# A change to a kernel

A Trainium2 kernel in raw Bass. Each change is traced through the code before it is run; then its result is given, and at the end why.

## The inputs

From the reference program:

~~~python
D_MODEL = 1024
BATCH = 1
SEQ = 1024
DEPTH = 1
HEAD_DIM = 64
BLOCK = 128
NEG_INF = -1e30
A_HEADS = 8
A_KV_HEADS = 2
A_WINDOW = 128
B_HEADS = 8
B_PATTERNS = ((128, 1), (512, 4), (2048, 16))
C_HEADS = 8
IDX_HEADS = 4
IDX_DIM = 64
TOPK_MAX = 256
D_HEADS = 8
N_BRANCH = 4
BRANCH_WIDTH = 8 * HEAD_DIM
N_ALIBI_HEADS = A_HEADS + B_HEADS + C_HEADS
D_FF = 2816
CONV_WIDTH = 3
LN_EPS = 1e-5
DEEPNORM_ALPHA = (2 * DEPTH) ** 0.25
DEEPNORM_BETA = (8 * DEPTH) ** -0.25
IN_SPLIT_SIZES = (
    A_HEADS * HEAD_DIM, A_KV_HEADS * HEAD_DIM, A_KV_HEADS * HEAD_DIM,
    B_HEADS * HEAD_DIM, B_HEADS * HEAD_DIM, B_HEADS * HEAD_DIM,
    C_HEADS * HEAD_DIM, HEAD_DIM, HEAD_DIM, IDX_HEADS * IDX_DIM, IDX_DIM, IDX_HEADS,
    D_HEADS * HEAD_DIM, D_HEADS * HEAD_DIM, D_HEADS * HEAD_DIM, D_HEADS,
)
IN_WIDTH = sum(IN_SPLIT_SIZES)
kernel_name = "hybrid_gated_parallel_mixer_deepnorm"
_drawn_inputs = setup_inputs
def setup_inputs(seed: int = 0) -> dict:
    key = jax.random.key(seed)
    ks = jax.random.split(key, 17)
    nrm = lambda k, shape, scale: jax.random.normal(k, shape, jnp.float32) * scale
    return {
        "x": nrm(ks[0], (BATCH, SEQ, D_MODEL), 1.0),
        "w_in": nrm(ks[1], (DEPTH, D_MODEL, IN_WIDTH), D_MODEL ** -0.5),
        "b_forget": jnp.linspace(1.0, 6.0, D_HEADS, dtype=jnp.float32)[None] + nrm(ks[2], (DEPTH, D_HEADS), 0.1),
        "sinks": nrm(ks[3], (DEPTH, A_HEADS), 0.5),
        "w_branch": nrm(ks[4], (DEPTH, N_BRANCH, BRANCH_WIDTH, D_MODEL), BRANCH_WIDTH ** -0.5),
        "w_gate": nrm(ks[5], (DEPTH, D_MODEL, N_BRANCH * D_MODEL), D_MODEL ** -0.5),
        "b_gate": nrm(ks[6], (DEPTH, N_BRANCH * D_MODEL), 0.1),
        "w_out": nrm(ks[7], (DEPTH, D_MODEL, D_MODEL), DEEPNORM_BETA * D_MODEL ** -0.5),
        "ln1_g": 1.0 + nrm(ks[8], (DEPTH, D_MODEL), 0.02),
        "ln1_b": nrm(ks[9], (DEPTH, D_MODEL), 0.02),
        "w_up": nrm(ks[10], (DEPTH, D_MODEL, D_FF), D_MODEL ** -0.5),
        "w_ffn_gate": nrm(ks[11], (DEPTH, D_MODEL, D_FF), D_MODEL ** -0.5),
        "conv_w": nrm(ks[12], (DEPTH, CONV_WIDTH, D_FF), CONV_WIDTH ** -0.5),
        "conv_b": nrm(ks[13], (DEPTH, D_FF), 0.02),
        "w_down": nrm(ks[14], (DEPTH, D_FF, D_MODEL), DEEPNORM_BETA * D_FF ** -0.5),
        "ln2_g": 1.0 + nrm(ks[15], (DEPTH, D_MODEL), 0.02),
        "ln2_b": nrm(ks[16], (DEPTH, D_MODEL), 0.02),
    }
def setup_inputs(seed=0):
    import zlib
    import numpy as np
    out = dict(_drawn_inputs(seed))
    spreads = {}
    factors = {'sinks': 6.62,
     'b_gate': 7.101,
     'ln1_g': 2.854,
     'ln1_b': 2.708,
     'conv_b': 8.0,
     'ln2_g': 2.863,
     'ln2_b': 2.858}
    for name, (base, spread) in spreads.items():
        noise = np.random.default_rng([zlib.crc32(name.encode()), seed]).standard_normal(out[name].shape)
        drawn = base * np.exp(spread * noise) if base else spread * noise
        out[name] = jnp.asarray(drawn.astype(out[name].dtype))
    for name, factor in factors.items():
        out[name] = (out[name] * factor).astype(out[name].dtype)
    return out
~~~

## The kernel

This version passes the check below. Parts that the changes do not touch are left out, as marked.

~~~python
import itertools
import math
from contextlib import ExitStack
import numpy as np
import concourse.bass as bass
from concourse import mybir
F32 = mybir.dt.float32
F32R = mybir.dt.float32r
BF16 = mybir.dt.bfloat16
U32 = mybir.dt.uint32
U8 = mybir.dt.uint8
ALU = mybir.AluOpType
ACT = mybir.ActivationFunctionType
P = 128
D_MODEL = 1024
SEQ = 1024
NTOK = SEQ // P
NKT = D_MODEL // P
HALF = 512
HD = 64
HEADS = 8
# ... lines 22 to 32 left out
A, B, C, D = range(4)
# ... lines 34 to 44 left out
F_AT = P - HEADS
# ... lines 46 to 197 left out
def steps():
    out = [("x",), ("ik_f_iw",), ("iq", 0), ("iq", 1), ("iw",), ("scores",), ("gates",)]
    for nb, br in enumerate(BRANCH_ORDER):
        out += [("q", br, 0), ("k", br, 0)] if br == B else [("heads", br)]
        out += [("v_c",)] if br == C else [("v", br, 0)]
        out += [("attn", br, pr) for pr in range(PAIRS)]
# ... lines 204 to 213 left out
PRODUCTS = products(NFF)
AT = {np_: q for q, np_ in enumerate(PRODUCTS)}
# ... lines 216 to 222 left out
OP_AHEAD = 6
# ... lines 224 to 245 left out
def build_layer(nc, x, w_in, b_forget, sinks, w_branch, w_gate, b_gate, w_out, ln1_g, ln1_b,
# ... lines 247 to 253 left out
    with ctx:
# ... lines 255 to 274 left out
        prob = sb("prob", [P, 3, SEQ], F32, mixer)
# ... lines 276 to 331 left out
        obank2 = ctx.enter_context(nc.psum_tensor("obank2", [P, 1024], F32))
# ... lines 333 to 336 left out
        c_dram = nc.dram_tensor("c_forget", [HEADS, SEQ], F32, kind="Internal").ap()
# ... lines 338 to 342 left out
        forget_set = sem("forget_set")
# ... lines 344 to 377 left out
        turned = sem("turned")
# ... lines 379 to 381 left out
        t_made = sem("t_made")
# ... lines 383 to 420 left out
        act_part = sem("act_part")
# ... lines 422 to 429 left out
        c_stored = sem("c_stored")
# ... lines 431 to 450 left out
        staged = prob[:, 2, :]
# ... lines 452 to 465 left out
        def prob_slot(br, u):
            k, w = u // 2 % PROB_SLOTS, u % 2
            if br == A:
                at = BANDED_PLACE * (2 * k + w) + 2 * P - units_of(A, 0)[u][4]
                return prob[:, :, :].rearrange("p r x -> p (r x)")[:, at:BANDED_PLACE * (2 * k + w + 1)]
            if k == 0:
                return prob[:, 1 - w, :]
            if k == 1 and w == 1:
                return prob[:, 2, :]
# ... lines 475 to 502 left out
        def ring_sources(step):
            kind = step[0]
            win = w_in[0]
            if kind == "iq":
                return [(w_tile(win, IQ + P * step[1], P), NKT, P, None)]
            if kind == "ik_f_iw":
                return [((w_tile(win, IK, 96), w_tile(win, IN_WIDTH - 32, 32)), NKT, P, None)]
            if kind in ("q", "k", "v"):
                col = {"q": Q_COL, "k": K_COL, "v": V_COL}[kind][step[1]]
                return [(w_tile(win, col + P * step[2], P), NKT, P, None)]
            if kind == "attn" and step[2] < PAIRS - 1:
                br, pr = step[1], step[2] + 1
                gate = [(w_tile(w_gate[0], br * D_MODEL + (gates_of(br) + pr - 1) * P, P), NKT, P, None)] if br == C and pr else []
                return [src for k in (("k", "q", "v") if br in (B, D) else ("q",)) for src in ring_sources((k, br, pr))
                        ] + gate
            if kind == "scores":
                return [(w_tile(w_gate[0], br * D_MODEL + dt * P, P), NKT, P, None) for br, dt in FILLER_GATES]
            if kind == "merge":
                br = step[1]
                res = [(w_tile(w_gate[0], br * D_MODEL, P), NKT, P, None)]
                for i in range(NKT // 2):
                    res.append((w_tile(w_branch[0, br], 2 * i * P, 2 * P, O_TILES), O_TILES, 2 * P, None))
                    if br == FINAL and i >= 2:
                        res += [wo_source(k) for k in (2 * i - 4, 2 * i - 3)]
                return res
            if kind == "outproj":
                return [wo_source(k) for k in range(4, NKT)]
            return []
# ... lines 531 to 533 left out
        for step in STEPS:
            ring_at[step] = len(ring_list)
            for source in ring_sources(step):
# ... lines 537 to 541 left out
        for g, (dram, *_rest) in enumerate(source for step in STEPS for source in ring_sources(step)):
# ... lines 543 to 591 left out
        def gate_raw_of(n):
            tile = prob if n % 2 else w_raw
# ... lines 594 to 598 left out
            return b[:, half_cols(1)] if p == 4 else gate_sums[:, SUM_OF[p], :]
        def gate_bias_of(br, dt):
            return gate_bias[:, br * NKT + dt:br * NKT + dt + 1]
        def tile_weights(tile):
            if tile not in HEAD_TILES:
                return w_tile(w_gate[0], tile[0] * D_MODEL + tile[1] * P, P)
            what, br = tile
            return w_tile(w_in[0], Q_COL[br] if what == "q" else CK if br == C else K_COL[br], P)
        def tile_kept(tile):
            return heads_dram[HEAD_TILES.index(tile)] if tile in HEAD_TILES else gates_dram[tile]
        def first_head(what):
            return o_t[:, 0 if what == "q" else 1, :]
        def placed_first(br, part):
            return 3 * (BRANCH_ORDER.index(br) - 1) + part
        gate_out = [o_t[:, 2, :], o_t[:, 3, :]]
        merge_places = (pair[0], chunk2, pair[1], obank2)
        def merge_at(br):
            return NKT * BRANCH_ORDER.index(br)
        def gate_place(br, dt):
            if br == FINAL:
                return dt % 2 if dt >= 4 else dt
            return dt if dt < GATE_HOMES else dt - 2
        def gate_home(br, dt):
            at = gate_place(br, dt)
            if at < 2:
                return prob[:, at, :]
# ... lines 625 to 631 stand in the diff
        def h_slot(n):
            return h_in[:, n // 4 % 2, n % 4, 0:HALF]
        def h_parts(n):
            s = n % H_OPS
            if s >= 8:
                return [h_more[:, s - 8, part, :] for part in range(2)]
            return [both[:, 4 + s, 0:HALF] if s < 4 else both[:, s - 4, HALF:SEQ] for both in (act_hi, act_lo)]
        down_places = ((pair[1][:, half_cols(0)], pair[1][:, half_cols(1)], chunk[0], chunk[1]),
                       (pair[0][:, half_cols(0)], pair[0][:, half_cols(1)], obank[0], obank[1]))
        def down_reads(i, t):
            return sum(len(DN_ADDED[p]) for p in DN_PRODUCTS[:i + 1])
        def down_released(n):
            i, k = n // KFF, n % KFF
            return (down_full[3], i + 1) if k == KFF - 1 else (down_used, n - i + 1)
        def down_weights(n):
            s = n % DN_SLOTS
            if s < 4:
                return dn_hi[:, s, :], dn_lo[:, s, :]
            both = (dn_more, dn_last)[s // 4 - 1]
            at = (s + 2 * (s < 8)) % 4
            return both[:, at, 0, :], both[:, at, 1, :]
        def summed_tile(n):
            if n == LAST:
                return [w_sum[:, 0:2, :], w_sum[:, 2:4, :]]
            if n == LAST - 1:
                return [tile[:, 0, :].rearrange("p (s x) -> p s x", s=2) for tile in (gate_raw, up_raw)]
            return [dn_sums[:, 0:2, :], dn_sums[:, 2:4, :]]
        @block.tensor
        def _(pe):
# ... lines 661 to 762 left out
            def scores(br, pr, u):
# ... lines 764 to 768 left out
            def attention(br, pr, filler, later_filler):
# ... lines 770 to 817 left out
                if (br, pr) == (C, 0):
                    fill(FIRST_C[0])
                    pe.wait_ge(first_placed, placed_first(br, 1))
                    scores(br, pr, 0)
                    scores(br, pr, 1)
                    fill(FIRST_C[1])
                if pr == 0:
                    scores(br, pr, 2)
                    scores(br, pr, 3)
# ... lines 827 to 836 left out
                for g in range(len(stream) + 2):
                    j, c = stream[g] if g < len(stream) else (NGROUPS, 1)
                    fill_at(g, 0)
                    for p, u in asked(br, pr, g):
# ... lines 841 to 846 left out
                        scores(br, p, u)
# ... lines 848 to 883 left out
            for at, step in enumerate(STEPS):
# ... lines 885 to 924 left out
                elif kind == "v":
# ... lines 926 to 930 left out
                    scores(step[1], step[2], 0)
                    for _part in range(2 if step[1] == B else 1):
                        next(tile)
                    scores(step[1], step[2], 1)
# ... lines 935 to 942 left out
                elif kind == "scores":
# ... lines 944 to 998 left out
                elif kind == "attn":
# ... lines 1000 to 1164 left out
        def _(sp):
            ring = Tally()
            def load_weights(source):
                dram, kt, cols, _k = source
                g = ring.next() - 1
                if g >= 2:
                    sp.wait_ge(lo_ready, g - 1)
                at = 0
                for view in dram if isinstance(dram, tuple) else (dram,):
                    width = view.shape[-1]
                    sp.dma_start(ring_view(w_raw, g, kt, cols)[:, :, at:at + width], view
                                 ).then_inc(raw_loaded[g % 2], 16)
                    at += width
# ... lines 1178 to 1244 left out
                sp.wait_ge(h_ready, n + 1)
                sp.dma_start(h_dram[n * P:(n + 1) * P, :], gelu_s[:, n % 2, :]).then_inc(h_stored[n % 2], 16)
            def load_h(n):
                p, k = DN_PRODUCTS[n // KFF], n % KFF
                if n >= H_SLOTS:
                    sp.wait_ge(split_done, DOWN_SPLITS + n - H_SLOTS + 1)
                if p in (1, 2, 3):
                    row = k + (p != 1) * KFF
                    sp.wait_ge(h_stored[row % 2], 16 * (row // 2 + 1))
                    src = h_dram[row * P:(row + 1) * P, half_cols(p == 3)]
                else:
                    sp.wait_ge(sums_stored[(KFF + k) % 2][DN_SUM[p] // 2], 16 * ((KFF + k) // 2 + 1))
                    src = down_dram[KFF + k, :, half_cols(DN_SUM[p])]
                sp.dma_start(h_slot(n), src).then_inc(h_loaded[n % H_SLOTS], 16)
            sp.wait_ge(x_loaded[0], 16)
            load_weights(ring_sources(STEPS[1])[0])
            for t in range(4, NTOK):
                sp.dma_start(mid[:, t, :], x[0, t * P:(t + 1) * P, :]).then_inc(x_loaded[t], 16)
                if t == 4:
                    load_weights(ring_sources(STEPS[2])[0])
            def forget_bias(h):
                if h == 0:
                    sp.wait_ge(c_stored, 16)
                sp.wait_ge(bias_used, h + 1)
                sp.dma_start((bias, dist)[h % 2][:, :], c_dram[h].partition_broadcast(P)
                             ).then_inc(c_bias[h % 2], 16)
# ... lines 1271 to 1278 stand in the diff
                    for source in ring_sources(("v", step[1], 0)) if step[1] != C else ():
                        load_weights(source)
                    load_heads(step[1])
                    if step[1] == D:
# ... lines 1283 to 1292 stand in the diff
                        for dt in {3: range(1, 4), 4: (4,)}.get(n, ()) if step[1] == FINAL else {3: range(1, 6)}.get(n, ()):
                            load_gate_tile(step[1], dt)
                    load_weights(source)
                if step[0] == "gates":
                    for k in range(2):
                        sp.wait_ge(lo_ready, ring_at["gates",] - 1 + k)
                        load_gate_raw(0, k)
                        if k == 0:
                            sp.wait_ge(filler_taken, 1)
                            sp.dma_start(gates_dram[FILLER_GATES[0]], bias).then_inc(filler_stored[0], 16)
                    sp.wait_ge(pair_free[0], score_uses[0])
                    for k in range(2):
                        load_gate_raw(1, k)
                    for n in range(NGATE):
                        if n < NGATE - 2:
                            sp.wait_ge(gate_op_lo, GATE_AT[n, 4] + 1)
                            for k in range(2):
                                load_gate_raw(n + 2, k)
                        elif n == NGATE - 2:
                            sp.wait_ge(gate_op_lo, GATE_AT[n, 4] + 1)
                            load_weights(*ring_sources(("q", B, 0)))
                            load_weights(*ring_sources(("k", B, 0)))
                        for k in range(2):
                            sp.wait_ge(gate_made[k], n + 1)
                            sp.dma_start(tile_kept(GATE_TILES[2 * n + k]), gate_out[k]).then_inc(gate_stored[k], 16)
                if step == ("attn", B, 0):
                    sp.dma_start(convb[:, :], conv_b[0].rearrange("(c p) -> p c", p=P),
# ... lines 1320 to 1323 left out
                if step[0] == "attn" and step[1] == D:
# ... lines 1325 to 1341 left out
                if step[0] == "up":
                    sp.wait_ge(t_lo, 16)
                    load_sum_inputs(0)
                    for n in range(NFF):
                        if n + 2 < NFF:
                            sp.wait_ge(op_lo, AT[n, 4] + 1)
                            load_up(n + 2)
                            load_gate(n + 2)
                        if n == LAST:
                            sp.wait_ge(product_done, AT[LAST, 1] + 1)
# ... lines 1352 to 1392 left out
        def _(act):
# ... lines 1394 to 1409 left out
            def ahead():
                if ring.n < len(ring_list):
                    split_weights()
# ... lines 1413 to 1425 left out
            def operands(last):
                while ops.n <= min(last, len(PRODUCTS) - 1):
                    q = ops.next() - 1
                    n, p = PRODUCTS[q]
                    if p in (1, 2):
                        act.wait_ge(up_loaded[n % 2], 16 * (n // 2 + 1))
                    elif p == 4:
                        act.wait_ge(gate_loaded[n % 2], 16 * (n // 2 + 1))
                    else:
                        act.wait_ge(sums_made, 4 * n + SUM_OF[p] + 1)
                    if q >= OP_SLOTS:
                        act.wait_ge(product_done, q - OP_SLOTS + 1)
                    nc.scalar.activation(operand(q, 0), operand_source(n, p), ACT.Copy).then_inc(op_hi, 1)
# ... lines 1439 to 1471 left out
            def take_first(n):
                act.wait_ge(product_done, AT[n, 1] + 1)
# ... lines 1474 to 1485 left out
            def split_down(n):
# ... lines 1487 to 1489 left out
                elif n >= 4:
                    act.wait_ge(product_done, len(PRODUCTS) if n >= 6 else AT[LAST, 1] + 1)
# ... lines 1492 to 1495 left out
            def split_h(n):
                if n >= H_OPS:
                    act.wait_ge(*down_released(n - H_OPS))
                elif n in (0, 4, 8):
                    act.wait_ge(product_done, AT[LAST, (2, 5, 4)[n // 4]] + 1)
# ... lines 1501 to 1548 left out
            def attention(br, pr):
# ... lines 1550 to 1577 left out
                for g in range(len(stream) + 3):
# ... lines 1579 to 1590 left out
                    if splits_at(br, pr, g):
                        ahead()
# ... lines 1593 to 1601 left out
            def first_heads(br):
# ... lines 1603 to 1607 left out
                if br != C:
                    first_half(br, 1)
                    ahead()
# ... lines 1611 to 1617 left out
                if br == D:
                    act.wait_ge(merge_free, merge_at(B) + NKT)
                    spill(NKT - 1)
            pt_released = released_chunks()
            for t in range(4):
                act.dma_start(mid[:, t, :], x[0, t * P:(t + 1) * P, :]).then_inc(x_loaded[t], 16)
            for step in STEPS:
                kind = step[0]
                if kind == "x":
                    for n in range(2 * NTOK):
                        t, c = n // 2, n % 2
                        act.wait_ge(x_turned, n + 1)
                        part(act_hi[:, 4 * c:4 * c + 4, t * P:(t + 1) * P],
                             x_bank(n).rearrange("p (k t) -> p k t", k=4))
                        if n == 13:
                            act.wait_ge(forget_set, 1)
                            act.dma_start(forget[F_AT:P, :], b_forget[0].rearrange("(h a) -> h a", a=1)
                                          ).then_inc(params_loaded, 16)
                            act.dma_start(sink[:, :], sinks[0].partition_broadcast(P)).then_inc(params_loaded, 16)
                        if n == 7:
                            split_weights(2)
                    act.wait_ge(x_taken, 2 * NTOK)
                    for p in X_SUMS[:2]:
                        for k in range(4):
                            x_sums_hi(p, k)
                elif kind == "iq":
# ... lines 1644 to 1650 stand in the diff
                    src = pair_in(step[1] in (B, D))
                    for e in range(2):
                        q_hi(step[1], step[2], e, src[e * HD:(e + 1) * HD, :])
                    ahead()
                elif kind == "k":
                    src = pair_in(step[1] == A)
                    for e in range(2):
                        k_hi(e, src[e * HD:(e + 1) * HD, :])
                    ahead()
                elif kind == "heads":
                    first_heads(step[1])
                    if step[1] != C:
                        other_heads(step[1])
                elif kind == "ik_f_iw":
                    src = pair_in(0)
                    ahead()
                    act.wait_ge(rows_staged, 1)
                    for r in range(2):
                        part(ik_hi[r * HD:(r + 1) * HD, :], src[0:HD, :])
                    rows = F_ROWS
                    act.wait_ge(x_taken, 3 * NTOK)
                    for k in range(4):
                        x_sums_hi(7, k)
                    act.wait_ge(vec_part, vparts.next())
                    nc.scalar.activation(prob[rows, 0, :], prob[rows, 0, :], ACT.Exp, scale=-1.0
                                         ).then_inc(act_step, 1)
                    act.wait_ge(act_step, 1)
                    part(prob[rows, 0, :], prob[rows, 0, :], ACT.Ln, bias=1.0)
# ... lines 1679 to 1689 left out
                elif kind == "scores":
                    banks = Tally()
                    for unit, (i, h) in enumerate(IDX_UNITS):
                        tiles[0].next()
                        if unit < 2:
                            act.wait_ge(c_stored, 16)
                        else:
                            act.wait_ge(pair_free[0], tiles[0].n - 2)
                        for (s, m), bank in zip(pieces((i + 1) * P), IDX_BANKS[unit]):
# ... lines 1699 to 1702 left out
                            nc.scalar.activation(prob[:, unit % 2, s:s + m], pair[0][:, bank * HALF:bank * HALF + m],
# ... lines 1704 to 1708 left out
                        elif unit == LAST_EARLY_SPLIT:
                            ahead()
                elif kind == "gates":
# ... lines 1712 to 1715 left out
                    for q, (n, p) in enumerate(GATE_PRODUCTS):
                        gate_operands(3 if p == 1 and n < 2 else q + OP_AHEAD)
                        if n == NGATE - 1 and p in (5, 7):
                            ahead()
# ... lines 1720 to 1745 left out
                elif kind == "attn":
                    attention(step[1], step[2])
                elif kind == "osplit":
                    at_merge = ring_at["merge", step[1], step[1] == BRANCH_ORDER[0]]
                    while ring.n <= at_merge + 1:
                        ahead()
# ... lines 1752 to 1756 left out
                    while ring.n <= at_merge + 2:
                        ahead()
                elif kind == "merge":
# ... lines 1760 to 1769 left out
                    for dt in range(2, NKT):
                        while ring.n <= ring_at[step] + (FINAL_WEIGHTS if br == FINAL else MERGE_WEIGHTS).get(dt, 0):
                            ahead()
# ... lines 1773 to 1783 left out
                                     bias=gate_bias_of(br, dt))
                        if br == B and dt - 3 in SPILLED:
                            act.wait_ge(merge_free, merge_at(B) + dt - 2)
                            spill(dt - 3)
                    if br == FINAL:
                        while ring.n <= ring_at["outproj",]:
                            ahead()
                        merged_hi(NKT - 2)
                        ahead()
                        merged_hi(NKT - 1)
                    if br == B:
                        for t in SPILLED:
                            if NKT - 4 < t < NKT - 1:
                                act.wait_ge(merge_free, merge_at(B) + t + 1)
                                spill(t)
                elif kind == "outproj":
                    for _tile in range(2):
                        ahead()
                    def x1_hi(row):
                        j, second = row // 2, row % 2
                        for c in range(second, 2):
                            act.wait_ge(turned, 2 * row + c + 1)
                            part(token_block(3 if second else 1 + c, 0, j),
                                 (obank if second else chunk)[c].rearrange("p (k t) -> p k t", k=4))
                        if not second:
                            act.wait_ge(b_ready, 3 * j + 1)
                            if j:
                                act.wait_ge(t_lo, 4 * j)
                            nc.scalar.activation(t_sum[:, 0, :], chunk[0], ACT.Copy).then_inc(t_base, 1)
                        else:
                            if j == 0:
                                act.wait_ge(lo_ready, len(ring_list))
                            else:
                                act.wait_ge(t_lo, 4 * j)
                                act.wait_ge(x1_stored[row - 3], 16)
                                act.wait_ge(x1_stored[row - 2], 16)
                            for i, p in enumerate((6, 5, 7, 4)):
                                act.wait_ge(t_made, 4 * j + T_MADE[p])
                                nc.scalar.activation(token_block(p, 0, j), t_source(p, row), ACT.Copy
                                                     ).then_inc(t_hi, 1)
                    for row in range(NTOK):
                        tiles[(row + 1) % 2].next()
                        if row >= 1:
                            x1_hi(row - 1)
                        if row == NTOK - 1:
                            take_first(0)
                        ln_root(row, 1)
                        if row in (5, 6):
                            operands(2 * row - 9)
                    take_first(1)
                    operands(AT[0, 5])
                    x1_hi(NTOK - 1)
                elif kind == "up":
                    for q in range(2, len(PRODUCTS)):
                        n, p = PRODUCTS[q]
                        operands(q + OP_AHEAD)
                        if p == 1:
                            take_first(n)
                            gelu(n - 1)
                        elif p == 7:
                            act.wait_ge(product_done, AT[n, 2] + 1)
                            if n >= 1:
                                act.wait_ge(conv_done, n)
                            nc.scalar.activation(up_s[:, 0:HALF], product_place(n, 2), ACT.Copy
                                                 ).then_inc(second_taken, 1)
                        elif p == 3:
                            if n == LAST:
                                split_h(0)
                                split_h(1)
                            if n == 0:
                                act.wait_ge(late_params, 16 * (2 + NCONV))
                            act.wait_ge(second_taken, n + 1)
                            act.wait_ge(combined, 5 * n + COMBINED[3])
                            if n >= 1:
                                act.wait_ge(h_ready, n)
                            nc.scalar.activation(conv_s[:, :], up_s[:, :], ACT.Identity, scale=convw[:, 2, n:n + 1],
                                                 bias=convb[:, n:n + 1]).then_inc(conv_set, 1)
                        elif p == 4:
                            if n == LAST:
                                for m in range(2, 6):
# ... lines 1864 to 1890 left out
        def _(pool):
# ... lines 1892 to 1904 left out
            def operands(last):
                while ops.n <= min(last, len(PRODUCTS) - 1):
                    q = ops.next() - 1
                    pool.wait_ge(op_hi, q + 1)
                    nc.gpsimd.tensor_tensor(operand(q, 1), operand_source(*PRODUCTS[q]), operand(q, 0).bitcast(F32),
                                            ALU.subtract).then_inc(op_lo, 1)
# ... lines 1911 to 1981 left out
            for step in STEPS:
                needed += len(ring_sources(step))
                if step[0] in ("x", "ik_f_iw", "iq", "iw", "scores"):
# ... lines 1985 to 2014 left out
                elif step[0] == "heads":
                    pass
                elif step[0] == "attn":
                    br, pr = step[1], step[2]
                    if (br, pr) == (C, 0):
                        normalise(br, 0)
                    if pr == 0:
                        normalise(br, 1)
                    if (br, pr) == (C, 0):
                        pool.wait_ge(merge_free, merge_at(A) + NKT)
                        nc.gpsimd.tensor_tensor(mid[:, NKT - 1, :], mid[:, NKT - 1, :], gate_home(A, NKT - 1), ALU.add
                                                ).then_inc(sum_done, 1)
                    for g in range(len(chunk_stream(br)) + 2):
                        for of_pair, u in asked(br, pr, g):
                            if u % 2 == 1:
                                normalise(br, u // 2, of_pair)
                        if br == A and pr < PAIRS - 1 and g == 4:
                            make_bias(pr + 1)
                        if splits_at(br, pr, g):
                            split_weights()
                else:
                    split_weights(min(needed + (1 if step[0] in ("v", "v_c") else 2), len(ring_list)) - ring.n)
                    if step[0] == "v":
                        normalise(step[1], 0)
                    if step == ("osplit", D):
                        pool.wait_ge(bias_used, 2 + HEADS)
# ... lines 2041 to 2051 stand in the diff
                        if j >= 1:
                            operands(2 * j - 1)
                if step[0] == "up":
                    for q in range(len(PRODUCTS)):
                        operands(q)
                if step[0] == "down":
                    for n in range(NDOWN):
                        split_down(n)
        @block.vector
        def _(dve):
            chunks, obanks, parts, own_steps = Tally(), Tally(), Tally(), Tally()
            tiles, halves, pts, exps_done, keys = (Tally(), Tally()), Tally(), Tally(), Tally(), Tally()
            def own(ins):
                ins.then_inc(vec_step, 1)
                dve.wait_ge(vec_step, own_steps.next())
            def signal(k=1):
                return nc.vector.memset(stat[:, 62 + k:63 + k], 0.0)
            def pair_in(k):
                dve.wait_ge(pair_full[k], tiles[k].next())
                return pair[k]
            def half_in(h):
                dve.wait_ge(half_full, halves.next())
                return pair[1][:, half_cols(h)]
            def chunk_in():
                c = chunks.next() - 1
                dve.wait_ge(chunk_full, c + 1)
                return chunk[c % 2]
            def act_wrote():
                dve.wait_ge(act_part, parts.next())
            def forget_sums():
                rows = F_ROWS
                z, az, ones = prob[rows, 1, :], prob[rows, 0, :], bias[rows, :]
# ... lines 2084 to 2087 left out
                act_wrote()
                own(nc.vector.scalar_tensor_tensor(z, z, 0.0, az, ALU.min, ALU.subtract))
            def forget_scan():
                z, az, ones = prob[F_ROWS, 1, :], prob[F_ROWS, 0, :], bias[F_ROWS, :]
                nc.vector.tensor_tensor_scan(az, ones, z, 0.0, ALU.mult, ALU.add).then_inc(forget_set, 1)
# ... lines 2093 to 2136 left out
            def topk_distances():
# ... lines 2138 to 2140 left out
                for i in range(FIRST_TOPK, NTOK):
                    n, b = (i + 1) * P, i - FIRST_TOPK
                    s = score[:, SC_OFF[i]:SC_OFF[i] + n]
                    equal, rank = prob[:, 2, 0:n], bias[:, 0:n]
# ... lines 2145 to 2210 left out
            def q_lo(br, pr, e, src, cols=slice(0, SEQ)):
                act_wrote()
# ... lines 2213 to 2258 left out
            def attention(br, pr):
                stream = chunk_stream(br)
                def pt(j, c):
# ... lines 2262 to 2264 left out
                    act_wrote()
# ... lines 2266 to 2268 left out
                def outputs(j):
                    e, m = groups(br)[j]
                    o = obanks.next() - 1
                    act_wrote()
# ... lines 2273 to 2337 left out
            def lo_part(dst, src, hi, waits=1):
                for _ in range(waits):
                    act_wrote()
# ... lines 2341 to 2357 left out
            def ln_inverse(t, which):
                act_wrote()
# ... lines 2360 to 2376 left out
            def operand_sums():
                for n in range(NFF):
# ... lines 2379 to 2386 left out
                    if n == LAST:
                        dve.wait_ge(op_lo, AT[LAST, 3] + 1)
# ... lines 2389 to 2391 left out
                    if n == LAST - 1:
                        dve.wait_ge(op_lo, AT[n, 4] + 1)
# ... lines 2394 to 2416 left out
            def weight_sums(last):
                while summed.n <= min(last, len(PRODUCTS) - 1):
                    q = summed.next() - 1
                    n, p = PRODUCTS[q]
                    if p not in (6, 7, 3):
                        continue
                    up, gate = up_raw[:, n % 2, :], gate_raw[:, n % 2, :]
                    a1, a2, b1, b2 = up[:, 0:HALF], up[:, HALF:SEQ], gate[:, 0:HALF], gate[:, HALF:SEQ]
                    s5, s6, s7, s3 = (w_sum[:, k, :] for k in range(4))
                    if n >= 1:
                        dve.wait_ge(op_lo, AT[n - 1, {6: 5}.get(p, p)] + 1)
                    if p == 6:
                        if n >= 1:
                            dve.wait_ge(sums_made, 4 * n)
                        dve.wait_ge(up_loaded[n % 2], 16 * (n // 2 + 1))
                        dve.wait_ge(gate_loaded[n % 2], 16 * (n // 2 + 1))
                        minus(s5, b1, b2, ALU.add).then_inc(sums_made, 1)
                        dve.wait_ge(sums_made, 4 * n + 1)
                        minus(s6, s5, a1).then_inc(sums_made, 1)
                    elif p == 7:
                        minus(s7, a1, b1).then_inc(sums_made, 1)
                    else:
                        dve.wait_ge(sums_made, 4 * n + 2)
                        minus(s3, a2, s6).then_inc(sums_made, 1)
# ... lines 2441 to 2482 left out
            nc.vector.memset(forget[F_ROWS, :], 0.0).then_inc(forget_set, 1)
            own(nc.vector.memset(bias[F_ROWS, :], 1.0))
            for step in STEPS:
# ... lines 2486 to 2526 left out
                elif kind == "iq":
                    k = 1 - step[1]
                    src = pair_in(k)
                    for e in range(2):
                        act_wrote()
                        last = nc.vector.scalar_tensor_tensor(
# ... lines 2533 to 2577 left out
                elif kind == "scores":
                    for i in range(FIRST_TOPK, NTOK):
                        n = (i + 1) * P
                        s = score[:, SC_OFF[i]:SC_OFF[i] + n]
                        for h in range(IDX_HEADS):
# ... lines 2583 to 2585 left out
                            r = prob[:, unit % 2, 0:n]
# ... lines 2587 to 2625 left out
                elif kind == "attn":
# ... lines 2627 to 2630 left out
                elif kind == "merge":
# ... lines 2632 to 2634 left out
                    if br != FINAL:
                        distances = MERGE_ROWS[br] * DISTANCE_PARTS - MERGE_PARTS[br][0]
                        topk_parts(MERGE_PARTS[br][0])
                    if br == A:
                        own(nc.vector.tensor_copy(dist_a[:], dist[:, SEQ - 2 * P:SEQ]))
                    for dt in range(NKT if br == FINAL else NKT - 1):
                        if br == FINAL and dt >= gates_of(br):
                            act_wrote()
                        gated(br, dt)
                        if br != FINAL and distances > 0:
                            topk_parts(min(MERGE_PARTS[br][1], distances))
                            distances -= MERGE_PARTS[br][1]
                            if br == B and distances <= 0:
                                signal().then_inc(bias_used, 2)
                        if br == FINAL and dt >= 1:
                            merged_lo(dt - 1)
                    if br == FINAL:
                        merged_lo(NKT - 1)
                elif kind == "outproj":
                    def token_sums(row):
                        j = row // 2
                        c2, e1, e2 = chunk[1], obank[0], obank[1]
                        s6, s5, s7, s4 = (t_source(p, row) for p in (6, 5, 7, 4))
                        dve.wait_ge(x1_stored[row - 1], 16)
                        dve.wait_ge(turned, 2 * row + 2)
                        if j:
# ... lines 2661 to 2669 stand in the diff
                        dve.wait_ge(t_made, 4 * j + 2)
                        minus(s7, s6, s7).then_inc(t_made, 1)
                        minus(s4, c2, s6).then_inc(t_made, 1)
                        dve.wait_ge(t_made, 4 * j + 4)
                        signal().then_inc(turned_free, 1)
                    def split_x1(row):
                        if row % 2 == 1:
                            token_sums(row)
                            return
                        for c in range(2):
                            dve.wait_ge(turned, 2 * row + c + 1)
                            lo_part(token_block(1 + c, 1, row // 2), chunk[c].rearrange("p (k t) -> p k t", k=4),
                                    token_block(1 + c, 0, row // 2)).then_inc(b_ready, 1)
                    dve.wait_ge(ln_loaded, 32)
                    for row, t in enumerate(ROWS):
                        if row == NTOK - 1:
                            split_x1(row - 1)
                        src = pair_in((row + 1) % 2)
                        dve.wait_ge(x_loaded[t], 32)
                        nc.vector.scalar_tensor_tensor(mid[:, row, :], mid[:, row, :], ALPHA, src[:, :],
                                                       ALU.mult, ALU.add).then_inc(pair_free[(row + 1) % 2], 1)
                        if 1 <= row < NTOK - 1:
                            split_x1(row - 1)
                        dve.wait_ge(pair_free[(row + 1) % 2], tiles[(row + 1) % 2].n)
                        layer_norm(row, 1).then_inc(x1_ready, 1)
                    weight_sums(AT[0, 6])
                    split_x1(NTOK - 1)
                    weight_sums(AT[0, 3])
                elif kind == "up":
                    def combine(n, p, dst, a, b, after=0):
                        dve.wait_ge(product_done, AT[n, p] + 1)
                        if after:
                            dve.wait_ge(combined, 5 * n + after)
                        minus(dst, a, b, ALU.add).then_inc(combined, 1)
                    def gated_h(n):
                        dve.wait_ge(gelu_done, n + 1)
                        dve.wait_ge(combined, 5 * n + COMBINED[4])
                        minus(gelu_s[:, n % 2, :], gelu_s[:, n % 2, :], gate_s[:, :], ALU.mult).then_inc(h_ready, 1)
                    for q in range(4, len(PRODUCTS)):
                        n, p = PRODUCTS[q]
                        first, place = first_s[:, n % 2, :], product_place(n, p)
                        if p == 6:
                            dve.wait_ge(first_taken, n + 1)
# ... lines 2713 to 2721 stand in the diff
                        elif p == 5:
                            if n >= 1:
                                dve.wait_ge(h_ready, n)
                            combine(n, p, gate_s[:, HALF:SEQ], first, place)
                        elif p == 7:
                            combine(n, p, gate_s[:, HALF:SEQ], gate_s[:, HALF:SEQ], place, COMBINED[5])
                        elif p == 3:
                            combine(n, p, up_s[:, HALF:SEQ], up_s[:, HALF:SEQ], place, COMBINED[6])
                            if n == LAST:
                                split_h(0)
                                split_h(1)
                        elif p == 4:
                            combine(n, p, gate_s[:, 0:HALF], first, place)
                            if n == LAST:
                                split_h(2)
                                split_h(3)
                            dve.wait_ge(conv_set, n + 1)
                            for back in (1, 2):
                                ins = nc.vector.scalar_tensor_tensor(
                                    conv_s[:, back:SEQ], up_s[:, 0:SEQ - back],
                                    convw[:, NCONV - 1 - back, n:n + 1], conv_s[:, back:SEQ], ALU.mult, ALU.add)
# ... lines 2743 to 2749 stand in the diff
                    split_h(4)
                    split_h(5)
                    gated_h(LAST)
                elif kind == "down":
                    def add_product(i, t):
                        p = DN_PRODUCTS[i]
                        place = down_places[DN_PLACE[p]][t]
                        dve.wait_ge(down_full[t], i + 1)
                        for tokens_half, s in DN_ADDED[p]:
                            row = mid[:, 4 * tokens_half + t, half_cols(s)]
                            if (p, (tokens_half, s)) in DN_FIRST:
                                dve.wait_ge(x_loaded[4 * tokens_half + t], 48)
                                nc.vector.scalar_tensor_tensor(row, row, ALPHA, place, ALU.mult, ALU.add
                                                               ).then_inc(down_free[t], 1)
                            else:
                                minus(row, row, place, ALU.add).then_inc(down_free[t], 1)
                    def added(t):
                        dve.wait_ge(down_free[t], adds[t])
                    adds = [0] * 4
                    for _step in range(4):
                        next(summing)
                    for n in range(6, H_OPS):
                        split_h(n)
                    for n in range(NDOWN):
                        if n + H_OPS < NDOWN:
                            split_h(n + H_OPS)
# ... lines 2776 to 2778 left out
                        elif i == 0:
                            continue
# ... lines 2781 to 2812 left out
def released_chunks():
    out = []
    pv, banks = 0, 0
    for step in steps():
        if step[0] != "attn":
            continue
# ... lines 2819 to 2841 left out
~~~

## The check

Each version is built for the chip and then run in the instruction-level simulator with its race detector on. The run must end, and the outputs must be finite and agree with the reference within bounds. A version can fail by a data race, a semaphore race, a deadlock, NaN or inf, wrong values, a read of memory that it has not written, or a refusal by the build. The simulator fills memory that was never written with NaN and refuses most reads of bytes that still belong to an earlier tile. The race detector takes semaphore waits and drains, with what follows from them, as order. Queue order serves between TensorE's matmuls and transposes, except in the row-tile case below; on another engine it does not order a compute instruction's write after an earlier compute instruction's read, whatever the distance. It also counts as data races, when nothing orders them, two engines on one PSUM bank and 32-partition quadrant, reads included; two matmuls from different row tiles of one tiling mode into one bank and quadrant; and two Pool instructions in which different Q7 cores both read or both write the same 16 partitions, the cores being counted from each operand's start partition. A wait on an engine's compute instruction covers its earlier compute instructions. Most reads of SBUF or PSUM bytes last written under another tensor's name are refused, padding included.

## Change 1, to the kernel above

~~~diff
--- before.py
+++ after.py
@@ -625,7 +625,7 @@
             return (bias, dist)[at - 2] if br == FINAL else o_t[:, at - 2, :]
         score_uses = []
         outproj_done = []
-        SUM_STEPS = ({5: 2, 7: 2}, {2: 2, 5: 1, 7: 1}, {2: 2, 5: 2})
+        SUM_STEPS = ({7: 4}, {2: 2, 5: 1, 7: 1}, {2: 2, 5: 2})
         early_down = [(LAST, p) for p in (2, 5, 7, 3)]
         def x_bank(n):
             return (chunk, obank)[n // 2 % 2][n % 2]
@@ -1271,8 +1271,6 @@
             for step in STEPS[3:]:
                 late = step[0] == "attn" and step[1] == D and 0 < step[2] < PAIRS - 1
                 if step[0] == "scores":
-                    sp.wait_ge(forget_set, 2)
-                    sp.dma_start(c_dram, prob[F_AT:P, 0, :]).then_inc(c_stored, 16)
                     sp.dma_start(gate_bias[:, :], b_gate[0].rearrange("(c p) -> p c", p=P),
                                  allow_slow_non_contiguous=True).then_inc(late_params, 16)
                 if step[0] == "heads":
@@ -1283,10 +1281,17 @@
                         forget_bias(0)
                         forget_bias(1)
                     for dt in range(GATE_HOMES, NKT):
+                        if step[1] == C and dt == NKT - 1:
+                            load_weights(ring_sources(("attn", C, 0))[0])
                         load_gate_tile(BRANCH_ORDER[BRANCH_ORDER.index(step[1]) - 1], dt)
                 for n, source in enumerate(ring_sources(step)):
+                    if step == ("attn", C, 0) and n == 0:
+                        continue
                     if step in (("q", B, 0), ("k", B, 0), ("v", D, 0), ("v", A, 0)):
                         continue
+                    if step[0] == "scores" and n == 2:
+                        sp.wait_ge(forget_set, 2)
+                        sp.dma_start(c_dram, prob[F_AT:P, 0, :]).then_inc(c_stored, 16)
                     if n == 1 and late:
                         forget_bias(2 * step[2] + 1)
                     if step[0] == "merge":
@@ -1644,7 +1649,8 @@
                     src = pair_in(1 - step[1])
                     for e in range(2):
                         part(iq_t[0:HD, 2 * step[1] + e, :], src[e * HD:(e + 1) * HD, :], scale=SCALE)
-                    ahead()
+                        if e == step[1]:
+                            ahead()
                     if step[1] == 1:
                         nc.scalar.activation(att[:, 0:1], ident[:, 0:1], ACT.Sigmoid)
                 elif kind == "q":
@@ -2041,11 +2047,9 @@
                         distances().then_inc(dist_ready, 1)
                 if step[0] == "outproj":
                     for j in range(4):
-                        if j == 3:
-                            operands(AT[0, 5])
                         for i, p in enumerate((6, 5, 7, 4)):
-                            if j == 3 and p in (7, 4):
-                                operands(AT[0, 7 if p == 7 else 3])
+                            if j == 3:
+                                operands(AT[0, 3 if p == 4 else p])
                             pool.wait_ge(t_hi, 4 * j + i + 1)
                             nc.gpsimd.tensor_tensor(token_block(p, 1, j), t_source(p, 2 * j + 1),
                                                     token_block(p, 0, j).bitcast(F32), ALU.subtract).then_inc(t_lo, 1)
@@ -2661,9 +2665,9 @@
                             dve.wait_ge(t_lo, 4 * j)
                         dve.wait_ge(t_base, j + 1)
                         minus(s5, e1, s7).then_inc(t_made, 1)
-                        act_wrote()
                         dve.wait_ge(t_made, 4 * j + 1)
                         minus(s6, e2, s5).then_inc(t_made, 1)
+                        act_wrote()
                         nc.vector.scalar_tensor_tensor(
                             token_block(3, 1, j), e2.rearrange("p (k t) -> p k t", k=4), 1.0,
                             token_block(3, 0, j).bitcast(F32), ALU.mult, ALU.subtract).then_inc(b_ready, 1)
@@ -2713,9 +2717,10 @@
                             if n >= 1:
                                 dve.wait_ge(conv_done, n)
                             combine(n, p, up_s[:, HALF:SEQ], first, place)
-                            weight_sums(q + OP_AHEAD + (n > 0))
                             if n == 1:
                                 gated_h(0)
+                            else:
+                                weight_sums(q + OP_AHEAD + (n > 0))
                         elif p == 1:
                             weight_sums(q + OP_AHEAD + 1)
                             gated_h(n - 1)
@@ -2743,7 +2748,7 @@
                                 if back == 1:
                                     own(ins)
                             ins.then_inc(conv_done, 1)
-                        if (n, p) not in ((0, 6), (0, 4)):
+                        if (n, p) not in ((0, 6), (0, 4), (1, 6)):
                             weight_sums(q + OP_AHEAD + 1)
                         for _step in range(SUM_STEPS[min(max(n - 1, 0), 1) + (n == LAST)].get(p, 0) if n else 0):
                             next(summing)
~~~

### Trace

1. Hunks in order.
   - `SUM_STEPS[0]`: `{5: 2, 7: 2}` becomes `{7: 4}`, which sets when the DVE generator `summing` runs in `up` for n = 1.
   - SP `scores`: the `c_dram` store (reads `prob[F_AT:P, 0, :]`, `forget_set`, `c_stored`) moves behind two weight loads.
   - SP `heads`: for C, the first source of `("attn", C, 0)` loads before gate tile 7, and that source is skipped later (`w_raw`, `raw_loaded`).
   - ACT `iq`: `ahead()` follows part `e == step[1]`.
   - Pool `outproj`: `operands(...)` for j = 3 is spread over the four `t_lo` trips.
   - DVE `token_sums`: `act_wrote()` moves from before `minus(s6, e2, s5)` to after it (`obank[1]`, `act_part`).
   - DVE `up`: `weight_sums` is dropped at (1, 6), in two places.

2. `SUM_STEPS`. Index `min(max(n-1,0),1)` is 0 only for n = 1, and `if n else 0` excludes n = 0. Two plus two steps become four, so the generator still advances 4 times. Product 7 follows product 5, since its `combine` takes `COMBINED[5]` as `after`. The steps only run later on the same engine. The generator's body is partly left out; nothing printed needs the first two at p = 5.

3. The store of `c_dram`. Does a source with `n == 2` exist in `scores`? `FILLER_GATES` is left out, so count ACT's splits: `split_weights(2)` takes g0 and g1, `ik_f_iw` takes g2, iq0 takes g3, iq1 takes g4, and `LAST_EARLY_SPLIT` needs another, g5. The two `ahead()` of `gates` match `q B` and `k B`. The fixed sources before the fillers are g0 to g2, so g3, g4 and g5 are fillers, at least three, and n = 2 is reached.

4. Can that store now come too late or hang? g3 waits `lo_ready` 2 and g4 waits 3, which are the splits of g0 to g2, all before `scores`. The store is issued before the load of g5. ACT's first write of `prob` rows 0 and 1 in `scores` is behind `act.wait_ge(c_stored, 16)`, and `forget_bias` also waits `c_stored`. Both readers and overwriters stay ordered; the move closes.

5. The early C load. `ring_sources(("attn", C, 0))` gives `q C 1` and one gate source, as `pr` = 1 is true. Between `heads` C and `attn` C 0 stands `v_c`, which has no source, so the ring number is the next one and the skip at n = 0 removes the duplicate. It waits `lo_ready, g - 1`, the split of g - 2, which belongs to the merge of the preceding branch. That merge has five sources; its fourth must be split before its fifth, and the gate tile 7 behind it is not an input of that split in any printed line. The w_raw reuse keeps its `lo_ready` guard.

6. ACT `iq`. For step 0, `ahead()` falls between the two parts. It needs g3 loaded, which SP now issues behind `lo_ready` 2 and no `forget_set`. DVE's `act_wrote()` counts see the same two parts in the same order. ACT blocked there waits on SP and Pool, neither of which waits for the second part. No cycle appears.

7. Pool `outproj`, j = 3. Old order: lo of 6 and 5, then t6, t5, lo 7, t7, lo 3, t4. New: lo 6, t6, lo 5, t5, lo 7, t7, lo 3, t4. ACT runs `operands(AT[0, 5])` before `x1_hi(NTOK - 1)`, so the `op_hi` for 6 and 5 precede the four `t_hi`. ACT's `x1_hi` for j = 3 waits `t_lo, 12`, earned in j = 2. So lo 5 moving past t6 holds nobody that Pool then waits for.

8. DVE `token_sums`. Row 1, j = 0: `e2 = obank[1]`. DVE now runs `minus(s5, e1, s7)`, waits `t_made` 1 (its own), and then `minus(s6, e2, s5)`, reading `obank[1]`. Only after it does `act_wrote()` wait.

9. What does ACT do with `obank[1]` then? In `x1_hi(1)`: `j, second = 0, 1`; the loop is `range(1, 2)`, so c = 1; `act.wait_ge(turned, 2 * row + c + 1)` is `turned` 4; then `part(token_block(3, 0, 0), obank[1]...)` reads all 128 partitions of the same bank. `obank` is a matmul-side bank: `x_bank` and `down_places` list it beside `chunk` and `pair` as places that TensorE fills, and the `turned` transposes land in it. Its declaration is left out, but a TensorE transpose output can lie only in PSUM.

10. Is there another order between these two reads? DVE's waits before `minus(s6, ...)` are `x1_stored[0]` 16, `turned` 4, `t_base` 1 and `t_made` 1. `t_base` is signalled by ACT in `x1_hi(0)`, an earlier call, so it does not cover the part of row 1. `turned` releases both engines together. `t_made` 1 comes from DVE alone. In the other direction ACT waits only `turned` before its part; its `t_made` waits follow it. `ln_root(row, 1)` for the next row comes after `x1_hi(row - 1)`, while DVE's `layer_norm` for that row comes after `split_x1(row - 1)`, so that pairing does not help either.

11. Middle and last trips. Row 3, j = 1: DVE adds `t_lo` 4 and `t_base` 2, both earned before ACT's part of row 3. Row 7, j = 3: `t_lo` 12, `t_base` 4, likewise. All four odd rows have the pair ACT read and DVE read of `obank[1]` with no order. The Trainium skill's PSUM page says that ScalarE and VectorE on one bank and quadrant collide even when both only read, and the check counts that as a data race. In the old text `act_wrote()` stood before `minus(s6, e2, s5)` and put ACT's read first; that edge is gone. The later `scalar_tensor_tensor` is still covered, but it is not the first DVE reader of the bank.

12. `weight_sums` at (1, 6). Skipped there, it is made up by the next product's call with `q + OP_AHEAD + 1`, and the loop `while summed.n <= ...` takes what was missed in order. Sums were already made several products ahead by the preceding call, so the next `combine` has its operands. This one closes without a hang.

13. The finding is the moved `act_wrote()`: from row 1 on, two engines read PSUM bank `obank[1]` in all four quadrants with nothing between them. No printed wait closes it on any schedule. No hang, unwritten read or illegal operand stands before it. The forecast is that the race detector reports a PSUM bank conflict in `outproj`.

Verdict before the run: it fails with a data race (chance of passing: 4 in 100).

### Result

The version failed with a data race.

~~~text
PsumBankConflict: PSUM bank conflict (core 0): DVE READ(obank2) and the earlier Activation READ(obank2) both use PSUM bank 7, partitions 0-31, and nothing orders them: the earlier instruction is Activation instruction #1089 and engine DVE is only synchronized with Activation instructions through #1088.
Prior Instruction I-16701 : ACT Activation wait:S[turned]>=4 out=[dt.float32r@act_hi_set+4608:[[8192, 128], [1024, 4], [1, 128]]] in=[dt.float32@obank2_set+512:[[1024, 128], [1, 512]], 0, 1, 0] func=ActivationFunctionType.Copy  update:S[act_part]++1
Current Instruction I-22998 : DVE TensorScalarPtr wait:S[t_made]>=1 out=[dt.float32@mid_set+512:[[8192, 128], [1, 512]]] in=[dt.float32@obank2_set+512:[[1024, 128], [1, 512]], 1, dt.float32@mid_set:[[8192, 128], [1, 512]]] op0=AluOpType.mult reverse0=False op1=AluOpType.subtract reverse1=False apply_transpose=False is_tensor_scalar_addr=False is_scalar_tensor_tensor=True is_tensor_tensor_scan=False negate_second_output=False  update:S[t_made]++1
~~~

## Trying a fix

Steps 8 to 11 found this fault: Activation's read of `obank2` behind `turned` 4 and DVE's behind `t_made` 1 meet in bank 7, with DVE synchronized only through #1088, not #1089. A repair must put `act_wrote()` back before `minus(s6, e2, s5)`.

~~~diff
--- before.py
+++ after.py
@@ -2666,7 +2666,7 @@
                         dve.wait_ge(t_base, j + 1)
                         minus(s5, e1, s7).then_inc(t_made, 1)
+                        act_wrote()
                         dve.wait_ge(t_made, 4 * j + 1)
                         minus(s6, e2, s5).then_inc(t_made, 1)
-                        act_wrote()
                         nc.vector.scalar_tensor_tensor(
                             token_block(3, 1, j), e2.rearrange("p (k t) -> p k t", k=4), 1.0,
~~~

The wait on `act_part` again stands before the first DVE read of `obank[1]`, so Activation's read comes first in all four odd rows, and the count of waits is unchanged. The other hunks stay as they are. The remaining risk is a second fault that this one hid, above all in `up`, where `weight_sums` is skipped at (1, 6) and the summing steps moved, or in the Pool order for j = 3. Chance of passing: 82 in 100.

The patched version passed the check.

The run confirms that with `act_wrote()` back before `minus(s6, e2, s5)` the version passes with every other hunk in place; it was not run on a chip. The patch cures the fault with the old order and no extra wait. The try's "must" is too strong: any order between the two reads satisfies the rule, so ACT's read could instead be made to wait for `minus(s6, e2, s5)`; that was not tried. It gives up the moved wait, and with it the overlap of that `minus` with ACT's read of `obank[1]`. The other hunks passed together; none was tested alone.

## Why change 1 failed

The rule, from the check and from the Trainium skill's PSUM page, is that two engines may not use one PSUM bank and quadrant unordered, reads included. Before the change `act_wrote()` stood ahead of DVE's first read of `obank[1]` in `token_sums` and put ACT's read first.

A chip can be harmed: the skill page measured ScalarE reads against VectorE reads on one bank and quadrant raising `PSUM_COLLISION` with wrong data when they overlap. Whether they overlap in this kernel is not run.

The trace in hindsight. The forecast was right, and steps 8 to 11 decided it. Step 3 inferred the third `scores` source by counting splits, with `FILLER_GATES` and `LAST_EARLY_SPLIT` left out; step 5 argued partly from the absence of a printed dependency, and step 12 assumed sums already made ahead. The failing run stopped at the conflict in `outproj`, so it settled the `token_sums` doubt but left open the hunks that come later, Pool's order for j = 3 and those in `up`. The patched version keeps all the other hunks of the change and passes, which supports those closures under the check, step 7's included, though only for the hunks together.

To carry over. When a wait on another engine's count is moved past an instruction, list every PSUM bank and quadrant that instruction touches and look for that engine on the same bank and quadrant with no other order between the two, counting reads against reads.
